# A change to a kernel

A Trainium2 kernel in raw Bass. Each change is traced through the code before it is run; then its result is given, and at the end why.

## The inputs

From the reference program:

~~~python
D_MODEL = 2048
BATCH = 1
SEQ = 256
DEPTH = 1
D_MIX = D_MODEL
D_SSM = D_MIX // 2
D_ATTN = D_MIX - D_SSM
HEAD_DIM = 64
N_HEADS = D_ATTN // HEAD_DIM
SSM_GROUP = 16
N_SSM_GROUPS = D_SSM // SSM_GROUP
SSM_STATE = 64
DILATIONS = ((128, 1), (512, 4), (2048, 16))
D_FF = ((8 * D_MODEL // 3 + 127) // 128) * 128
DT_MIN = 0.001
DT_MAX = 0.1
EPS = 1e-6
NEG_INF = -1e30
_first_inputs = first_inputs
_narrow_inputs = first_inputs
GRID_W = 64
CTX_LEN = 256
NH_A = 8
DK_A = 128
DV_A = 256
QK_A = NH_A * DK_A
V_A = NH_A * DV_A
CONV_W = 3
CHUNK = 64
M_INIT = -1e30
NH_B = 16
NKV_B = 4
HD_B = 128
Q_B = NH_B * HD_B
KV_B = NKV_B * HD_B
ROT_HALF = HD_B // 2
ROPE_THETA = 10000.0
Q_BLOCK = 128
ALPHA = (2 * DEPTH) ** 0.25
BETA = (8 * DEPTH) ** -0.25
KV_WIDTHS = (2 * QK_A, V_A, 4 * NH_A, KV_B, KV_B)
N_KV = 2 * QK_A + V_A + 4 * NH_A + 2 * KV_B
OUT_WIDTHS = (V_A, V_A, Q_B, Q_B, 2 * D_MODEL)
N_IN = N_KV + 2 * V_A + 2 * Q_B + 2 * D_MODEL
_drawn_inputs = setup_inputs
def setup_inputs(seed=0):
    out = dict(first_inputs(seed))
    for name, value in second_inputs(seed + 1).items():
        if name != "x":
            out[name + "_2"] = value
    return out
def setup_inputs(seed=0):
    import zlib
    import numpy as np
    out = dict(_drawn_inputs(seed))
    spreads = {}
    factors = {}
    for name, (base, spread) in spreads.items():
        noise = np.random.default_rng([zlib.crc32(name.encode()), seed]).standard_normal(out[name].shape)
        drawn = base * np.exp(spread * noise) if base else spread * noise
        out[name] = __import__('jax').numpy.asarray(drawn.astype(out[name].dtype))
    for name, factor in factors.items():
        out[name] = (out[name] * factor).astype(out[name].dtype)
    return out
~~~

## The kernel

This version passes the check below. Parts that the changes do not touch are left out, as marked.

~~~python
from contextlib import ExitStack
import numpy as np
import concourse.bass as bass
from concourse import mybir
F32 = mybir.dt.float32
F32R = mybir.dt.float32r
ALU = mybir.AluOpType
ACT = mybir.ActivationFunctionType
X_AXIS = mybir.AxisListType.X
P = 128
SEQ = 256
D = 2048
KT = D // P
# ... lines 14 to 19 left out
ST = 32
# ... lines 21 to 24 left out
LEAD = 4
# ... lines 26 to 29 left out
NH_B, NKV_B, HD_B = 16, 4, 128
# ... lines 31 to 38 left out
DOWN_CHUNKS = 22
# ... lines 40 to 48 left out
AT = plan()
TOTAL_CHUNKS = AT["end"][0]
class Steps:
    def __init__(self, eng, sem):
        self.eng, self.sem, self.n = eng, sem, 0
# ... lines 54 to 59 left out
def build(nc, A, out):
    ctx = ExitStack()
    with ctx:
# ... lines 63 to 72 left out
        class Region:
            def __init__(self, offset):
                self.o = offset
            def __call__(self, name, shape, dt=F32):
                t = at(name, shape, dt, offset=self.o)
                self.o += -(-4 * int(np.prod(shape[1:])) // 32) * 32
                return t
        resid = at("resid", [P, 2, D])
        act_hi = at("act_hi", [P, KT, SEQ], F32R)
        act_lo = at("act_lo", [P, KT, SEQ], F32R)
# ... lines 83 to 116 left out
        pst = ctx.enter_context(nc.psum_tensor("pst", [P, 4, BLK], F32))
        w_raw_ready = [sem(f"w_raw_ready{s}") for s in range(SLOTS)]
        w_hi_done, w_lo_done, w_used = sem("w_hi_done"), sem("w_lo_done"), sem("w_used")
        fetched = [sem("fetched_a"), sem("fetched_b")]
# ... lines 121 to 129 left out
        mod_ready = [sem("mod_ready0"), sem("mod_ready1")]
        mod_used, mod_summed, mod_added, mod_done = (sem("mod_" + n) for n in ("used", "summed", "added", "done"))
# ... lines 132 to 162 left out
        def split_ahead(eng, s0, k, i, nch, first=LEAD, last=None):
# ... lines 164 to 171 left out
        def block_product(pe, s0, c0, hi, lo, par, nch, pair, between=None, turning=None, n=BLK, halves=False, first_k=0):
            pe.wait_ge(fetched[par], pair + 1)
            for j in range(nch):
                if turning is not None:
                    turning.before_chunk(j)
                pe.wait_ge(w_lo_done, c0 + j + 1)
                slot = (s0 + j) % SLOTS
                for kk in range(2):
                    k = 2 * j + kk
                    wh = w_hi[:, slot, kk * n:(kk + 1) * n]
                    wl = w_lo[:, slot, kk * n:(kk + 1) * n]
                    for h in range(2):
                        kx = (k + first_k) % (2 * nch)
                        xh, xl = hi[:, kx, h * P:(h + 1) * P], lo[:, kx, h * P:(h + 1) * P]
                        o = acc[:, par, h, 0:n]
                        pe.matmul(o, xh, wh, start=k == 0, stop=False)
                        pe.matmul(o, xh, wl, start=False, stop=False)
                        mm = pe.matmul(o, xl, wh, start=False, stop=k == 2 * nch - 1)
                    if halves and kk == 0:
                        between()
                mm.then_inc(w_used, 1)
                if between is not None:
                    between()
# ... lines 195 to 232 left out
        def norm_mean_dve(dve, name, width=D):
# ... lines 234 to 242 left out
        def norm_dve(dve, name, width=D):
# ... lines 244 to 276 left out
        class TurnedLater:
            def __init__(self, pe, name, src, tiles_at, sources=None):
                self.pe, self.name, self.src, self.tiles_at, self.sources = pe, name, src, tiles_at, sources
                self.n = 0
            def __call__(self):
                for k in self.tiles_at.get(self.n, ()):
                    turn_pe(self.pe, self.name, self.src, k, self.sources)
                self.n += 1
# ... lines 285 to 294 left out
            def between():
                for k in tiles_at.get(n[0] - 2, ()):
                    turn(eng, name, tiles=(k,))
                n[0] += 1
# ... lines 299 to 302 left out
        class MergeLast:
            def __init__(self, pe):
                self.pe = pe
# ... lines 306 to 312 left out
        def merge_last(turn):
# ... lines 314 to 317 left out
            done = []
            return behind
        class TurnedFirst:
            def __init__(self, pe, *parts, upto=None):
                self.pe, self.tiles, self.upto = pe, [], upto
                for name, src in parts:
                    t0, c0, n, normed = turns[name]
                    self.tiles += [(name, src, t0 + k, k, c0 if normed else None) for k in range(n)]
                self.t0, self.issued = self.tiles[0][2], 0
# ... lines 327 to 345 left out
        class HaAhead:
            def __init__(self, turns):
                self.turns, self.n = turns, 0
            def __call__(self):
                j = self.n - 24
                self.n += 1
                if 0 <= j < HA_AHEAD // 2:
                    if j == 0:
                        self.turns.pe.wait_ge(gr_copied, 1)
                    self.turns.issue(2 * j + 2)
        def ha_ahead(turn, eng, n0):
            n = [0]
            def between():
                j = n[0] - n0
                n[0] += 1
                if 0 <= j < HA_AHEAD // 2:
                    turn(eng, "ha", mh_col, tiles=(2 * j, 2 * j + 1))
# ... lines 363 to 376 left out
        ROW_SLOT = (0, 0, KT // 2)
# ... lines 378 to 412 left out
        class RowsFirst:
            def __init__(self, pe, use, loaded=None, ahead=0):
                self.pe, self.use, self.loaded, self.ahead = pe, use, loaded, ahead
            def before_chunk(self, j):
                for p in range(2 * j, 2 * j + 2) if j < 2 else (4, 5) if j == 2 else (6, 7) if j == 4 else ():
# ... lines 418 to 421 left out
                    if self.ahead and p % 2 == 0:
                        self.pe.wait_ge(fetched[p // 2 % 2], AT["ffn2"][1] + 1)
# ... lines 424 to 427 left out
        class RowsAhead:
            def __init__(self, pe):
                self.pe, self.n = pe, 0
            def __call__(self):
                p = self.n - 24
                self.n += 1
                if 0 <= p < LEAD:
                    self.pe.wait_ge(fetched[p // 2], AT["w_out"][1] + 2)
                    rows_turn_pe(self.pe, 2, p)
        def rows_ahead(turned, rows, wait, n0):
            n = [0]
            def behind(eng, j):
                turned(eng, j)
                n[0] += 1
                if n0 <= n[0] < n0 + LEAD // 2:
                    if wait:
                        eng.wait_ge(w_used, AT["ffn2"][0] - 4)
# ... lines 445 to 462 left out
        class RowsLast:
            def __init__(self, pe):
                self.pe = pe
# ... lines 466 to 494 left out
        NB = 11
        LAST = D_FF - (NB - 1) * BLK
# ... lines 497 to 516 stand in the diff
                    pool.wait_ge(mod_used, 2 * n - 2)
                pool.dma_start(mod_ring[int(n >= 8 * MOD_PASSES["ffn2"])][n % 2][:].rearrange("p (k n) -> p k n", k=2),
                               cols(A["w_mod_2"], 2 * (n % 8), MOD_BLOCK[n // 8] * BLK)).then_inc(mod_ready[n % 2], 16)
        def mod_pair_dve(dve, n_use, mod, n):
            p, _, v = mod
            dve.wait_ge(mod_ready[n % 2], p * 64 + 16 * (n // 2 + 1))
            part = pst[:, 2, :]
# ... lines 524 to 529 stand in the diff
                    ins = dve.scalar_tensor_tensor(out=mod_sum[:] if k == KT - 1 else part, in0=w, scalar=c, in1=part,
                                                   op0=ALU.mult, op1=ALU.add)
                ins.then_inc(mod_used, 1)
        def mod_sum_pe(pe, p):
            pe.wait_ge(mod_used, p * 16 + 16)
            pe.wait_ge(mod_added, p + 1)
            for t in range(4):
                mm = pe.matmul(pst[:, 3, t:t + 1], mod_sum[:, t * P:(t + 1) * P], ones_col[:], start=True, stop=True)
            mm.then_inc(mod_summed, 1)
        def mod_add_dve(dve, mod):
            p, blk, v = mod
            dve.wait_ge(mod_summed, p + 1)
# ... lines 542 to 548 stand in the diff
        def width(b):
            return LAST if isinstance(b, int) and b == NB - 1 else BLK
        def load_rows(sp, j):
            q = (0, 1, None, 2, 3)[j] if j < 5 else None
            if q is not None:
# ... lines 554 to 560 stand in the diff
                            between(sp, j)
                        load_chunk(sp, s + 8 * m + j, cols(w, 2 * j, b * BLK, width(b)), c + 8 * m + j)
            ffn_iterations(sp, name, it)
            s1 = AT[name][0] + 16 * NB
            wd = w_down.rearrange("(k p) n -> p k n", p=P)
            with sp.Fori(0, 2) as i:
                for j in range(2 * DOWN_CHUNKS):
                    k, q = 2 * (j % DOWN_CHUNKS), j // DOWN_CHUNKS
# ... lines 569 to 573 left out
        def hi_tiles(act, n_use, b):
            act.wait_ge(g_turned, b + (NB * n_use + 1))
            act.activation(g_hi[:, tiles_of(b), :], turned_tiles[:, 0:width(b) // P, :], ACT.Copy).then_inc(g_hi_done, 1)
        def lo_tiles(dve, n_use, b):
            dve.wait_ge(g_hi_done, b + (NB * n_use + 1))
            dve.tensor_tensor(g_lo[:, tiles_of(b), :], turned_tiles[:, 0:width(b) // P, :],
                              g_hi[:, tiles_of(b), :].bitcast(F32), ALU.subtract).then_inc(g_lo_done, 1)
        def turn_gated(pe, n_use, b, p):
            pe.wait_ge(fetched[1], p + 2)
            pe.wait_ge(g_lo_done, b + (NB * n_use + 1))
            for t in range(width(b) // P):
                for h in range(2):
                    mm = pe.transpose(turned_tiles[:, t, h * P:(h + 1) * P],
# ... lines 587 to 593 stand in the diff
                        round_chunk(act, s + j)
                        first_step_act(act, 2 * n_use, j)
                    act.wait_ge(cn_rstd, 2 * n_use + 1)
                else:
                    split_ahead(act, s, 16, i, 16, LEAD, 8 + LEAD)
                act.wait_ge(w_used, c + 8)
                act.wait_ge(fetched[1], p + 1)
                for h in range(2):
                    ins = act.activation(silu_gate[:, h, 0:n], acc[:, 0, h, 0:n], ACT.Silu, scale=rstd[:, h:h + 1])
                ins.then_inc(fetched[0], 1)
                if not first(b):
                    hi_tiles(act, n_use, b - 1)
                split_ahead(act, s, 16, i, 16, 8 + LEAD, 16 + LEAD)
                if n_use == 0 and first(b):
                    act.wait_ge(c_loaded, 32)
                    act.activation(c_act[:], c_col[:].rearrange("p v k -> p k v"), ACT.Silu).then_inc(c_silu, 1)
                if n_use == 0 and isinstance(b, int) and b in (0, NB - 1):
                    ssm_params_act(act, int(b > 0))
# ... lines 612 to 618 stand in the diff
                        rest_chunk(dve, s + j)
                        first_step_dve(dve, 2 * n_use, j, loaded)
                    split_ahead(dve, s, 16, i, 16, 8 + LEAD, 16 + LEAD)
                    if n_use == 0:
                        dve.wait_ge(c_silu, 2)
                else:
                    for j in range(16):
# ... lines 626 to 631 stand in the diff
                dve.wait_ge(fetched[0], p + 2)
                if not first(b):
                    dve.wait_ge(g_turned, b + b0)
                for h in range(2):
# ... lines 636 to 653 stand in the diff
        down_banks = (acc[:, 0, :, :], pst[:, 2:4, :], acc[:, 1, :, :], pst[:, 0:2, :])
        def down_evacuated(eng, q, p, n_use):
            if q % 2:
                eng.wait_ge(pst_evac, 2 * n_use + (q + 1) // 2)
            else:
                eng.wait_ge(fetched[q // 2], p + NB + 2)
# ... lines 660 to 663 left out
        def cx_turn_pe(pe, h, g, p0):
# ... lines 665 to 667 left out
            if n == 0:
                pe.wait_ge(fetched[0], p0 + NB + 2)
# ... lines 670 to 690 left out
        def cx_step_dve(dve, q, j):
            if q and j == LEAD + 1:
                dve.wait_ge(*((pst_evac, 2 + q // 2) if q % 2 == 0 else (fetched[q // 2], AT["ffn2"][1] + NB + 2)))
# ... lines 694 to 708 left out
            for h, g in cx_evacuations(q, j):
# ... lines 710 to 715 left out
                dve.tensor_tensor(act_lo[:, 4 * g:4 * g + 4, h * P:(h + 1) * P], ctx_tmp[:],
                                  act_hi[:, 4 * g:4 * g + 4, h * P:(h + 1) * P].bitcast(F32), ALU.subtract).then_inc(cx_lo, 1)
                dve.wait_ge(cx_lo, 4 * h + g + 1)
        def down_pe(pe, name, n_use, chained):
            s0, p0 = AT[name]
            s1 = s0 + 16 * NB
            pe.wait_ge(g_lo_done, NB * (n_use + 1))
            for q in range(4):
                if q % 2 == 0:
                    pe.wait_ge(fetched[q // 2], p0 + NB + 1)
                for j in range(DOWN_CHUNKS):
                    if q == 0 and j == TURN_AT:
                        turn_gated(pe, n_use, NB - 1, p0 + NB - 1)
                    if q == 0 and j == DOWN_CHUNKS - 2:
                        pe.wait_ge(g_lo_done, NB * (n_use + 1) + 1)
                    if q and chained and j == TURN_AT:
# ... lines 732 to 739 stand in the diff
                        cx_turn_pe(pe, q - 1, CX_TURN_AT[q].index(j), p0)
                    if q == 1 and chained and j in (8, 12):
                        state_b_turn_pe(pe, j // 12, p0)
                    if q == 1 and chained and j == DOWN_CHUNKS - 6:
                        direct_terms_pe(pe, p0)
                    if q == 2 and chained and j == 0:
                        pe.wait_ge(direct_stored, 1)
                    pe.wait_ge(w_lo_done, s1 + DOWN_CHUNKS * q + j + 1)
# ... lines 748 to 757 left out
                    mm.then_inc(w_used, 1)
        def down_act(act, name, n_use, chained):
            s0, p0 = AT[name]
            s1 = s0 + 16 * NB
            for q in range(4):
                for j in range(LEAD, DOWN_CHUNKS + LEAD):
# ... lines 764 to 768 left out
                    elif q:
                        if j in (TURN_AT + LEAD, TURN_AT + LEAD + 1):
                            rows_hi_act(act, 1, 2 * q - 2 + j - TURN_AT - LEAD)
                        elif q == 1 and j in (13, 17):
                            state_b_store_act(act, j // 17)
        def down_dve(dve, name, n_use, chained):
# ... lines 775 to 782 stand in the diff
            for q in range(4):
                for j in range(LEAD, DOWN_CHUNKS + LEAD):
                    rest_chunk(dve, s1 + DOWN_CHUNKS * q + j)
# ... lines 786 to 794 stand in the diff
                        if j in (TURN_AT + LEAD, TURN_AT + LEAD + 1):
                            rows_lo_dve(dve, 1, 2 * q - 2 + j - TURN_AT - LEAD)
                        elif j == TURN_AT + LEAD + 2:
                            rows_stats_dve(dve, q - 1)
                        elif j == DOWN_CHUNKS and q == 1:
                            direct_terms_dve(dve)
                dve.wait_ge(w_used, s1 + DOWN_CHUNKS * (q + 1))
# ... lines 802 to 804 left out
                ins.then_inc(pst_evac if q % 2 else fetched[q // 2], 1)
                if chained:
                    dve.wait_ge(*((pst_evac, (q + 1) // 2) if q % 2 else (fetched[q // 2], p0 + NB + 2)))
# ... lines 808 to 810 left out
        def pairs(eng, name, body, unrolled=False, peeled=0):
            s0, p0, nch, nb = job(name)
# ... lines 813 to 821 left out
        def stream_sp(sp, name, w, col0, first_k=0):
# ... lines 823 to 829 left out
        def stream_pe(pe, name, between=None, turning=None, halves=False, operand=None, flip=0, first_k=0):
            nch = job(name)[2]
            x_hi, x_lo = (act_hi, act_lo) if operand is None else operands(operand)
            def body(i, s, c, p):
                for m in range(2):
                    if s + nch * m == LAST_BLOCK:
                        last_product(pe, x_hi, x_lo, m, p)
                        continue
                    block_product(pe, s + nch * m, c + nch * m, x_hi, x_lo, (m + flip) % 2, nch, p, between,
                                  turning if isinstance(i, int) and i == 0 and m == 0 else None, halves=halves, first_k=first_k)
            pairs(pe, name, body, between is not None, 0 if turning is None else 1)
        def stream_split(eng, name, fetch=None, between=None, unrolled=False, after=None, late=None):
            nch = job(name)[2]
            waiting = []
            def fetch_waiting():
                for c, args in waiting:
                    eng.wait_ge(w_used, c)
                    fetch(*args)
                del waiting[:]
            def body(i, s, c, p):
                for m in range(2):
# ... lines 851 to 868 left out
                    if fetch is not None and s + nch * m < LAST_BLOCK:
                        eng.wait_ge(w_used, c + nch * (m + 1))
# ... lines 871 to 873 left out
        def spread(step, eng, steps, *names, skip=0, parts=1, early=None, tail=0):
            chunks = sum(job(name)[2] * job(name)[3] for name in names) * parts - skip - tail
            state = [-skip, 0]
            def between():
                if early is not None:
                    early(eng, state[0] + skip)
                state[0] += 1
                while state[1] < min(state[0] * steps // chunks, steps):
                    step(eng, state[1])
                    state[1] += 1
            return between
# ... lines 885 to 889 left out
        u_t = r("u_t", [P, 8, SEQ])
# ... lines 891 to 931 left out
        tq_turned, tq_fetched = sem("tq_turned"), [sem("tq_fetched_act"), sem("tq_fetched_dve")]
        at_scores, at_max, at_probs, at_turned, at_copied, at_out, at_fetched = (
            sem("at_" + n) for n in ("scores", "max", "probs", "turned", "copied", "out", "fetched"))
        sp_act, sp_ready, sp_recip, tables_ready = (sem("sp_" + n) for n in ("act", "ready", "recip", "tables"))
        pool_steps, ssm_z = sem("pool_steps"), sem("ssm_z")
        ssm_b, ssm_b_read, ssm_s, ssm_y_done, ssm_gelu = (
            sem(n) for n in ("ssm_b", "ssm_b_read", "ssm_s", "ssm_y_done", "ssm_gelu"))
        glu_sig, glu_out = sem("glu_sig"), sem("glu_out")
        def fetch_prj(act, dst):
            def fetch(m, blk, p):
                for h in range(2):
                    ins = act.activation(dst[:, h, bass.ds(blk * BLK, BLK)], acc[:, m, h, :],
                                         ACT.Copy, scale=rstd[:, h:h + 1])
                ins.then_inc(fetched[m], 1)
# ... lines 946 to 975 stand in the diff
            if s == 0:
                for par in range(2):
                    pe.wait_ge(y_stored[par], 2)
# ... lines 979 to 1009 left out
        def attention1_step_act(act, s):
# ... lines 1011 to 1022 left out
            if 0 <= n < N_PAIRS1:
# ... lines 1024 to 1026 left out
                act.activation(probs_t[:, n % 2, :, :], pst[:, 2:4, 0:3 * P], ACT.Copy).then_inc(at_copied, 1)
# ... lines 1028 to 1237 left out
        def lam_b_store_act(act, half):
            act.wait_ge(lam_b_turned, half + 1)
            for part, b in enumerate((lb_re, lb_im)):
                act.activation(b[:, 4 * half:4 * half + 4, :], pst[:, 2 + part, :].rearrange("p (c s) -> p c s", c=4),
                               ACT.Copy).then_inc(lam_b_stored, 1)
# ... lines 1243 to 1266 left out
        def near_tables_pool(pool, steps):
            pool.wait_ge(w_used, AT["ffn1"][0] + 16 * NB + 3 * DOWN_CHUNKS + 6)
# ... lines 1269 to 1284 left out
        UNITS = ST // 2
        OUT_LAG = 1
        SSM_STEPS = UNITS + 1 + OUT_LAG
        SSM_SKIP, SSM_TAIL = 5, 4
        def ssm_input_pe(pe, u):
            if u >= 1:
                pe.wait_ge(ssm_b_read, u)
# ... lines 1292 to 1299 left out
        def ssm_output_pe(pe, c):
            pe.wait_ge(ssm_s, 2 * c + 2)
            if c >= 2:
                pe.wait_ge(ssm_gelu, c - 1)
            y = pst[:, 2 + c % 2, :]
            tiles = [(st_s[:, v // 2, :, v % 2], 4 * c + v, slice(32 * v, 32 * v + 32)) for v in range(4)]
            for s, i, j in tiles:
                pe.matmul(y[j, 0:FRAME], direct[j, 0, c, :], u_t[j, c, 0:FRAME], start=True, stop=False)
            for part, table in enumerate((cl_re, cl_im)):
                for s, i, j in tiles:
                    pe.matmul(y[j, 1:FRAME], table[:, i, :], s[:, part, 0:FRAME - 1], start=False, stop=part == 1)
            for s, i, j in tiles:
                pe.matmul(y[j, FRAME:SEQ], direct[j, 1, c, :], u_t[j, c, FRAME:SEQ], start=True, stop=False)
            for part, table in enumerate((cf_re, cf_im)):
                for s, i, j in tiles:
                    mm = pe.matmul(y[j, FRAME:SEQ], table[:, i, :], s[:, part, :], start=False, stop=part == 1)
            mm.then_inc(ssm_y_done, 2)
        def ssm_half_pe(pe, n):
            i = n // 2
            if n == 0:
                for par in range(2):
                    pe.wait_ge(tq_fetched[par], 2)
                pe.wait_ge(b_ready, 32)
                pe.wait_ge(lam_b_stored, 4)
                pe.wait_ge(lam_c_done, 2)
# ... lines 1325 to 1354 stand in the diff
                return
            if i % 4 == 0:
                dve.wait_ge(tables_ready, i // 4 + 1)
            dve.wait_ge(ssm_b, i + 1)
            if i >= 2:
                dve.wait_ge(ssm_s, i - 1)
# ... lines 1361 to 1372 left out
            dve.sem_inc(ssm_b_read, 1)
# ... lines 1374 to 1378 left out
        def ssm_steps_pool(pool, steps):
            M, A_, S = ALU.mult, ALU.add, ALU.subtract
            for i in range(UNITS):
                pool.wait_ge(ssm_z, i + 1)
                if i >= 2:
                    pool.wait_ge(ssm_y_done, i - 1)
# ... lines 1385 to 1392 left out
                steps.did(pool.tensor_tensor(o[:, 0], o[:, 0], z[:, 1], S))
                steps.did(pool.tensor_tensor(o[:, 1], o[:, 1], z[:, 0], A_))
# ... lines 1395 to 1400 stand in the diff
            dve.tensor_tensor(act_lo[:, 2 * n:2 * n + 2, :], u_t[:, 2 * n:2 * n + 2, :],
                              act_hi[:, 2 * n:2 * n + 2, :].bitcast(F32), ALU.subtract).then_inc(y_lo, 1)
        def y_turn_pe(pe):
            for par in range(2):
                pe.wait_ge(tq_fetched[par], 6)
# ... lines 1406 to 1411 left out
        def y_store(eng, par, copy):
            for h in range(2):
                eng.wait_ge(y_turned, 2 * par + h + 1)
                copy(ssm_y[:, h, par * BLK:(par + 1) * BLK], pst[:, 2 * par + h, :]).then_inc(y_stored[par], 1)
        def glu_pe(pe):
            s0, p0 = AT["glu"]
            for m in range(2):
                pe.wait_ge(fetched[m], p0 + 1)
            for m in range(2):
                if m:
                    pe.wait_ge(fetched[0], p0 + 2)
                for j in range(4):
                    if m == 0:
                        pe.wait_ge(y_lo, j + 1)
                    pe.wait_ge(w_lo_done, s0 + 4 * m + j + 1)
# ... lines 1427 to 1436 left out
                    mm.then_inc(w_used, 1)
                    for s in range(ATT1_FIRST[4 * m + j], ATT1_FIRST[4 * m + j + 1]):
                        attention1_step_pe(pe, s)
        def glu_act(act):
            s0 = AT["glu"][0]
# ... lines 1442 to 1450 left out
        def glu_dve(dve):
            s0 = AT["glu"][0]
            for j in range(8):
                for s in range(ATT1_FIRST[j], ATT1_FIRST[j + 1]):
                    attention1_step_dve(dve, s)
                    if s == ATT1_FIRST[3]:
                        dve.wait_ge(w_used, s0 + 4)
# ... lines 1458 to 1465 left out
            dve.wait_ge(w_used, s0 + 8)
            glu_bias_dve(dve, 1)
        def glu_bias_dve(dve, m):
            dve.wait_ge(row_ready, 16)
            cs = slice(m * BLK, (m + 1) * BLK)
            dve.tensor_tensor(glu_in[:, :, cs], acc[:, 1, :, :],
                              row_bglu[:, cs].unsqueeze(1).broadcast_to([P, 2, BLK]), ALU.add).then_inc(fetched[m], 1)
        def glu_sigmoid_act(act, m):
            act.wait_ge(fetched[m], AT["w_out"][1] + 1)
            o = glu_in[:, :, m * BLK:(m + 1) * BLK]
            act.activation(o, o, ACT.Sigmoid).then_inc(glu_sig, 1)
        def glu_product_dve(dve, m):
            dve.wait_ge(glu_sig, m + 1)
            for par in range(2):
                dve.wait_ge(y_stored[par], 2)
# ... lines 1481 to 1486 left out
                    turn(eng, "ssm", gains[:, 2, 0:8], tiles=left.pop(0))
            return behind
        def fetch_residual(dve):
            def fetch(m, blk, p):
                o = resid[:, :, bass.ds(blk * BLK, BLK)]
                dve.tensor_tensor(o, acc[:, m, :, :], o, ALU.add).then_inc(fetched[m], 1)
# ... lines 1493 to 1620 left out
        class UxTurns:
            def __init__(self, pe):
                self.pe, self.p = pe, 0
            def __call__(self):
                p, pe = self.p, self.pe
                self.p += 1
                if p >= UX_PAIRS:
                    return
                if p == 0:
                    pe.wait_ge(ux_ready, 2)
                    pe.wait_ge(gt_done, 1)
                if p >= 4:
                    pe.wait_ge(ux_stored, p - 3)
                for t in range(2):
                    for h in range(2):
                        mm = pe.transpose(pst[:, p % 4, t * SEQ + h * P:t * SEQ + (h + 1) * P],
                                          cen[:, h, (2 * p + t) * P:(2 * p + t + 1) * P], ident[:])
                mm.then_inc(ux_turned, 1)
        def ux_store_act(act):
            n = [0]
            def between():
                p = n[0] - 2
                n[0] += 1
                if p >= UX_PAIRS + 2:
                    act.wait_ge(w_used, AT["x_qk"][0] - 8 + p - UX_PAIRS - 1)
                    ux_hi_act(act, p - UX_PAIRS - 2)
                if not 0 <= p < UX_PAIRS:
                    return
                act.wait_ge(ux_turned, p + 1)
                for t in range(2):
                    k = 2 * p + t
                    ins = act.activation(ux_t[:, k, :], pst[:, p % 4, t * SEQ:(t + 1) * SEQ], ACT.Identity,
                                         scale=mod_col[:, KT + k, 0:1], bias=mod_col[:, k, 0:1])
                ins.then_inc(ux_stored, 1)
# ... lines 1655 to 1657 left out
            def between():
                p = n[0] - UX_PAIRS - 5
                n[0] += 1
                if p >= 0:
                    ux_lo_dve(dve, p)
# ... lines 1663 to 1671 left out
        class UxSplit:
            def __init__(self, pe):
                self.pe = pe
# ... lines 1675 to 1726 left out
        def gates_dve_scan(dve, n_use):
# ... lines 1728 to 1740 left out
            if n_use == 0:
# ... lines 1742 to 1744 left out
                for d in range(2):
                    last = 0 if d else SEQ - 1
# ... lines 1747 to 2045 left out
        def gated_dve(dve, dst, base, kind=None):
# ... lines 2047 to 2147 left out
        TURN_BANKS = (0, 2, 4, 12)
        def qk_turn_pe(pe, use, b):
            dst = qk_norm(use)[3]
            pe.wait_ge(hn_turnable, 2 * use + 2 + (2 * (b // 4) if use == 2 else 0))
            done = TURN_BANKS[use] + b
# ... lines 2153 to 2159 left out
        def qk_store_act(act, use, b):
            done = TURN_BANKS[use] + b
# ... lines 2162 to 2270 left out
        def bb_fetch(dve):
            def fetch(m, blk, p):
# ... lines 2273 to 2275 left out
                dve.tensor_tensor(o, o, g, A_).then_inc(fetched[m], 1)
            return fetch
        def gate_rows_pe(pe):
            pe.wait_ge(mod_added, N_MODS + 1)
# ... lines 2280 to 2283 left out
        def gate_rows_pool(pool):
            pool.wait_ge(gr_copied, 1)
            for k in range(KT):
                pool.wait_ge(w_used, AT["x_zb"][0] + 2 * k + 1)
                pool.dma_start(gate_row[:, k * P:(k + 1) * P],
                               gate_rows[k:k + 1, :].unsqueeze(1).broadcast_to([1, P, P])).then_inc(gr_spread, 16)
        def wo_fetch(dve):
            def fetch(m, blk, p):
# ... lines 2292 to 2298 left out
                dve.scalar_tensor_tensor(out=o, in0=o, scalar=ALPHA, in1=t, op0=M_, op1=A_).then_inc(fetched[m], 1)
                dve.wait_ge(fetched[m], p + 2)
# ... lines 2301 to 2307 left out
        def end_dve(dve):
            dve.wait_ge(ln_loaded, 32)
            tail = slice(3 * BLK, D)
            for h in range(2):
                if h:
                    dve.wait_ge(w_used, TOTAL_CHUNKS)
# ... lines 2314 to 2364 left out
        def _(act):
            act.wait_ge(consts_ready, 32)
            for j in range(LEAD):
                rows_hi_act(act, 0, j)
                round_chunk(act, j)
            ffn_act(act, "ffn1", 0)
            down_act(act, "ffn1", 0, True)
# ... lines 2372 to 2383 stand in the diff
            glu_sigmoid_act(act, 1)
            turn_act(act, "att", gains[:, 2, 8:16], dst=8, tiles=range(4, 8))
            act.wait_ge(glu_out, 2)
            norm_act(act, "ssm", ssm_y, junk_lo_ssm)
            turn_act(act, "ssm", gains[:, 2, 0:8], tiles=(0, 1))
            stream_split(act, "w_out", after=rows_ahead(ssm_turns(turn_act), rows_hi_act, True, 28), unrolled=True)
# ... lines 2390 to 2392 left out
            def store(place):
                def fetch(m, blk, p):
                    act.activation(place(blk), acc[:, m, :, :], ACT.Copy).then_inc(fetched[m], 1)
                return fetch
            def store_values(dst):
                def fetch(m, blk, p):
                    act.activation(dst[:, :, bass.ds(blk * 2, 2), 0:DV_A],
                                   acc[:, m, :, :].rearrange("p h (n v) -> p h n v", v=DV_A), ACT.Copy).then_inc(fetched[m], 1)
# ... lines 2401 to 2425 left out
        def _(dve):
            nonlocal steps
            steps = Steps(dve, dve_steps)
            dve.sem_inc(fetched[0], 1)
            dve.sem_inc(fetched[1], 1)
            dve.sem_inc(g_lo_done, 1)
            dve.sem_inc(mod_added, 1)
            dve.wait_ge(consts_ready, 32)
            for j in range(LEAD):
                rows_lo_dve(dve, 0, j)
                rest_chunk(dve, j)
            dve.memset(ones_col[:], 1.0).then_inc(c_silu, 1)
# ... lines 2438 to 2448 stand in the diff
            turn_dve(dve, "att", gains[:, 2, 8:16], dst=8, tiles=(2, 3))
            glu_product_dve(dve, 1)
            turn_dve(dve, "att", gains[:, 2, 8:16], dst=8, tiles=range(4, 8))
            norm_dve(dve, "ssm", HALF)
            turn_dve(dve, "ssm", gains[:, 2, 0:8], tiles=(0, 1))
            stream_split(dve, "w_out", fetch_residual(dve), after=rows_ahead(ssm_turns(turn_dve), rows_lo_dve, False, 29), unrolled=True)
# ... lines 2455 to 2465 left out
            stream_split(dve, "x_qk", between=spread(ctx_step_dve, dve, CTX_STEPS, "x_qk", skip=8,
                                                     early=lambda dve, n: ux_lo_dve(dve, n + LEAD)))
# ... lines 2468 to 2480 left out
            stream_split(dve, "ba", ba_fetch(dve), turned_later(dve, turn_dve, "ob", OB_AT))
            stream_split(dve, "bb", bb_fetch(dve), turned_later(dve, turn_dve, "merge", MERGE_AT))
            stream_split(dve, "wo", wo_fetch(dve), after=merge_last(turn_dve))
            end_dve(dve)
        @block.tensor
        def _(pe):
            pe.wait_ge(consts_ready, 32)
# ... lines 2488 to 2496 stand in the diff
            stream_pe(pe, "w_out", rows_ahead, turning=TurnedFirst(pe, ("att", att), ("ssm", ssm_y),
                                                       upto=(6, 8, 8, 12, 14, 16, 16, 16)),
                      first_k=8)
            ffn_pe(pe, "ffn2", 1, RowsFirst(pe, 2, ahead=LEAD))
            down_pe(pe, "ffn2", 1, False)
            pe.wait_ge(cx_lo, 8)
            stream_pe(pe, "ctx_k")
# ... lines 2504 to 2526 left out
        def _(pool):
            steps = Steps(pool, pool_steps)
            pool.wait_ge(w_used, 8)
# ... lines 2530 to 2536 left out
            pool.wait_ge(w_used, AT["w_u"][0])
# ... lines 2538 to 2541 left out
            pool.wait_ge(ssm_y_done, UNITS)
# ... lines 2543 to 2552 left out
            pool.wait_ge(w_used, AT["ffn2"][0])
            mod_loads_pool(pool, 8 * MOD_PASSES["ffn2"], 8 * N_MODS - 4)
            for h in range(2):
                if h:
                    pool.wait_ge(cx_turned, 4)
                else:
                    pool.wait_ge(g_turned, 2 * NB)
# ... lines 2560 to 2564 left out
            pool.wait_ge(mod_used, 16 * N_MODS)
# ... lines 2566 to 2574 left out
def lay_out(inputs):
# ... lines 2576 to 2615 left out
    half = HD_B // 4
# ... lines 2617 to 2643 left out
~~~

## The check

Each version is built for the chip and then run in the instruction-level simulator with its race detector on. The run must end, and the outputs must be finite and agree with the reference within bounds. A version can fail by a data race, a semaphore race, a deadlock, NaN or inf, wrong values, a read of memory that it has not written, or a refusal by the build. The simulator fills memory that was never written with NaN and refuses most reads of bytes that still belong to an earlier tile.

## Change 1, to the kernel above

~~~diff
--- before.py
+++ after.py
@@ -497,20 +497,24 @@
         MOD_PASSES = {"ffn1": 0, "ffn2": 9}
         MOD_BLOCK = tuple(range(8)) + (8,) + tuple(range(8)) + (9, 10, 11)
         N_MODS = len(MOD_BLOCK)
+        MOD_SUM_AT, MOD_ADD_AT = 2, 3
         def mod_pass(n_use, b):
-            if isinstance(b, int):
-                p = b - 1 + 9 * n_use
-                return p, MOD_BLOCK[p], 0
-            return b + (9 * n_use - 1), b - 1, 1 - n_use
+            if not isinstance(b, int):
+                return b + (9 * n_use - 1), b - 1, 1 - n_use
+            if b == 0 or (n_use == 0 and b == NB - 1):
+                return None
+            p = b - 1 + 9 * n_use
+            return p, MOD_BLOCK[p], int(p < 8)
         def ffn_iterations(eng, name, it):
             s0, p0 = AT[name]
             n_use = int(name == "ffn2")
-            it(0, s0, s0, p0, None, None)
-            with eng.Fori(1, NB - 2) as i:
-                it(i, s0, i * 16 + s0, i + p0, i, mod_pass(n_use, i))
+            for b in (0, 1):
+                it(b, s0 + 16 * b, s0 + 16 * b, p0 + b, None, mod_pass(n_use, b), None)
+            with eng.Fori(2, NB - 2) as i:
+                it(i, s0, i * 16 + s0, i + p0, i, mod_pass(n_use, i), mod_pass(n_use, i - 1))
             for b in (NB - 2, NB - 1):
                 s = s0 + 16 * b
-                it(b, s, s, p0 + b, None, mod_pass(n_use, b) if b < NB - 1 or n_use else None)
+                it(b, s, s, p0 + b, None, mod_pass(n_use, b), mod_pass(n_use, b - 1))
         def mod_loads_pool(pool, first, last):
             for n in range(first, last):
                 if n >= 2:
@@ -524,6 +528,8 @@
             for k in (2 * n, 2 * n + 1):
                 w, c = mod_ring[n_use][n % 2][:, (k % 2) * BLK:(k % 2 + 1) * BLK], c_act[:, k, v:v + 1]
                 if k == 0:
+                    if not isinstance(p, int) or p:
+                        dve.wait_ge(mod_used, p * 16)
                     ins = dve.tensor_scalar(part, w, c, None, ALU.mult)
                 else:
                     dve.wait_ge(mod_used, p * 16 + k)
@@ -542,7 +548,7 @@
             t = bass.ds(blk * 4, 4)
             dve.tensor_tensor(mod_col[:, t, v], pst[:, 3, 0:4], b_mod_col[:, t], ALU.add).then_inc(mod_added, 1)
         def mod_scale_dve(dve):
-            dve.wait_ge(mod_added, N_MODS)
+            dve.wait_ge(mod_added, N_MODS + 1)
             dve.tensor_scalar(mod_col[:, KT:2 * KT, :], mod_col[:, KT:2 * KT, :], 1.0, None, ALU.add).then_inc(mod_done, 1)
         def first(b):
             return isinstance(b, int) and b == 0
@@ -554,7 +560,7 @@
                 sp.dma_start(resid[:, :, q * BLK:(q + 1) * BLK],
                              A["x"].rearrange("(h p) d -> p h d", p=P)[:, :, q * BLK:(q + 1) * BLK]).then_inc(x_ready[q], 16)
         def ffn_sp(sp, name, w_gate, w_up, w_down, between=None):
-            def it(b, s, c, p, i, mod):
+            def it(b, s, c, p, i, mod, last):
                 for m, w in enumerate((w_gate, w_up)):
                     for j in range(8):
                         if first(b) and m == 0 and between is not None:
@@ -587,7 +593,7 @@
                                       gated[:, h, t * P:(t + 1) * P], ident[:])
             mm.then_inc(g_turned, 1)
         def ffn_act(act, name, n_use):
-            def it(b, s, c, p, i, mod):
+            def it(b, s, c, p, i, mod, last):
                 n = width(b)
                 if first(b):
                     for j in range(LEAD, 8 + LEAD):
@@ -612,7 +618,7 @@
             ffn_iterations(act, name, it)
         def ffn_dve(dve, name, n_use, loaded=None):
             b0 = NB * n_use
-            def it(b, s, c, p, i, mod):
+            def it(b, s, c, p, i, mod, last):
                 n = width(b)
                 if first(b):
                     for j in range(LEAD, 8 + LEAD):
@@ -626,6 +632,8 @@
                         split_ahead(dve, s, 16, i, 16, j + LEAD, j + LEAD + 1)
                         if j == 7:
                             lo_tiles(dve, n_use, b - 1)
+                        if last is not None and j == MOD_ADD_AT:
+                            mod_add_dve(dve, last)
                         if mod is not None and j % 2 == 0:
                             mod_pair_dve(dve, n_use, mod, j // 2)
                 dve.wait_ge(w_used, c + 16)
@@ -636,18 +644,19 @@
                     ins = dve.scalar_tensor_tensor(out=gated[:, h, 0:n], in0=acc[:, 1, h, 0:n], scalar=rstd[:, h:h + 1],
                                                    in1=silu_gate[:, h, 0:n], op0=ALU.mult, op1=ALU.mult)
                 ins.then_inc(fetched[1], 1)
-                if mod is not None:
-                    mod_add_dve(dve, mod)
             ffn_iterations(dve, name, it)
         def ffn_pe(pe, name, n_use, turning):
-            def it(b, s, c, p, i, mod):
-                block_product(pe, s, c, act_hi, act_lo, 0, 8, p, None, turning if first(b) else None, n=width(b),
-                              first_k=ROW_SLOT[2 * n_use])
+            def it(b, s, c, p, i, mod, last):
+                done = [0]
+                def between():
+                    done[0] += 1
+                    if done[0] == MOD_SUM_AT:
+                        mod_sum_pe(pe, last[0])
+                block_product(pe, s, c, act_hi, act_lo, 0, 8, p, between if last is not None else None,
+                              turning if first(b) else None, n=width(b), first_k=ROW_SLOT[2 * n_use])
                 if not first(b):
                     turn_gated(pe, n_use, b - 1, p - 1)
                 block_product(pe, s + 8, c + 8, act_hi, act_lo, 1, 8, p, None, n=width(b), first_k=ROW_SLOT[2 * n_use])
-                if mod is not None:
-                    mod_sum_pe(pe, mod[0])
             ffn_iterations(pe, name, it)
         TURN_AT = 4
         MOD_LAST_AT = tuple(range(LEAD, LEAD + 16, 2))
@@ -732,8 +741,8 @@
                         down_evacuated(pe, q - 1, p0, n_use)
                         for p in (2 * q - 2, 2 * q - 1):
                             rows_turn_pe(pe, 1, p)
-                    if not chained and q == 0 and j == DOWN_CHUNKS - 3:
-                        mod_sum_pe(pe, N_MODS - 1)
+                    if not chained and q == 0 and j in (2, DOWN_CHUNKS - 3):
+                        mod_sum_pe(pe, N_MODS - 1 - int(j == 2))
                     if q == 1 and j == 0:
                         pe.wait_ge(mod_added, N_MODS + 1 if n_use else MOD_PASSES["ffn2"] + 1)
                     if not chained and j in CX_TURN_AT[q]:
@@ -775,8 +784,6 @@
             s0, p0 = AT[name]
             s1 = s0 + 16 * NB
             last_mod = (N_MODS - 1, MOD_BLOCK[-1], 0)
-            if not chained:
-                mod_scale_dve(dve)
             if chained:
                 dve.wait_ge(sp_ready, 2)
                 dve.reciprocal(pr(T1), pr(DEN)).then_inc(sp_recip, 1)
@@ -786,9 +793,12 @@
                     if q == 0 and j == TURN_AT + LEAD:
                         lo_tiles(dve, n_use, NB - 1)
                     if not chained and q == 0 and j in MOD_LAST_AT:
+                        if j == LEAD + 4:
+                            mod_add_dve(dve, (N_MODS - 2, MOD_BLOCK[-2], 0))
                         mod_pair_dve(dve, n_use, last_mod, MOD_LAST_AT.index(j))
                     elif not chained and q == 0 and j == DOWN_CHUNKS + 1:
                         mod_add_dve(dve, last_mod)
+                        mod_scale_dve(dve)
                     if not chained:
                         cx_step_dve(dve, q, j)
                     elif q:
@@ -946,30 +956,34 @@
             return fetch
         TQ = ([(u_t, u_nat, 0, n) for n in range(4)] + [(q_t, prj, 0, n) for n in range(4)] +
               [(k_t, prj, HALF, n) for n in range(4)])
-        def turn_qku_pe(pe, first, last, after):
+        def tq_bank(n):
+            return n % 4 if n < 4 else n % 2
+        def turn_qku_pe(pe, first, last, blocks):
             for m in range(2):
-                pe.wait_ge(fetched[m], AT[after][1] + 1)
+                pe.wait_ge(fetched[m], AT["w_qkv"][1] + blocks // 2 + 1)
             for n, (dst, src, col, t) in list(enumerate(TQ))[first:last]:
                 if n >= 4:
-                    pe.wait_ge(tq_fetched[n % 2], (n - 4) // 2 + 1)
+                    pe.wait_ge(tq_fetched[n % 2], n // 2)
                 for tt in range(2):
                     for h in range(2):
                         c = col + (2 * t + tt) * P
-                        mm = pe.transpose(pst[:, n % 4, tt * SEQ + h * P:tt * SEQ + (h + 1) * P],
+                        mm = pe.transpose(pst[:, tq_bank(n), tt * SEQ + h * P:tt * SEQ + (h + 1) * P],
                                           src[:, h, c:c + P], ident[:])
                 mm.then_inc(tq_turned, 1)
         def turn_qku_fetch(eng, par, first, last, copy):
             for n, (dst, src, col, t) in enumerate(TQ):
                 if n % 2 == par and first <= n < last:
                     eng.wait_ge(tq_turned, n + 1)
-                    o, i = dst[:, 2 * t:2 * t + 2, :], pst[:, n % 4, :].rearrange("p (a t) -> p a t", a=2)
+                    if n >= 4:
+                        eng.wait_ge(ssm_s, 8 if n < 8 else 2 * n - 6)
+                    o, i = dst[:, 2 * t:2 * t + 2, :], pst[:, tq_bank(n), :].rearrange("p (a t) -> p a t", a=2)
                     if n < 4:
                         o = o.rearrange("p a (two s) -> p a s two", two=2)
                         i = i.rearrange("p a (s two) -> p a s two", two=2)
                     copy(o, i).then_inc(tq_fetched[par], 1)
         N_PAIRS1 = N_HEADS1 // 2
         ATT1_STEPS = N_PAIRS1 + 4
-        ATT1_AT = (2, 2, 2, 2, 2, 2, 1, 1)
+        ATT1_AT = (1, 2, 2, 2, 3, 3, 1, 0)
         ATT1_FIRST = tuple(sum(ATT1_AT[:j]) for j in range(9))
         ATT1_ROWS = ((0, P), (P, 3 * P))
         def attention1_step_pe(pe, s):
@@ -1325,30 +1339,59 @@
                 pe.wait_ge(direct_stored, 1)
             if n % 2 == 0 and i < UNITS:
                 ssm_input_pe(pe, i)
-            elif n % 2 and 0 <= i - 1 - OUT_LAG < UNITS and (i - OUT_LAG) % 2 == 0:
+            elif n % 2 and 0 <= i - 1 - OUT_LAG < UNITS - 1 and (i - OUT_LAG) % 2 == 0:
                 ssm_output_pe(pe, (i - 1 - OUT_LAG) // 2)
         class InputTurns:
             def __init__(self, pe):
                 self.pe = pe
             def before_chunk(self, j):
                 if 1 <= j <= 4:
-                    turn_qku_pe(self.pe, j - 1, j, "w_qkv")
+                    turn_qku_pe(self.pe, j - 1, j, 0)
         def input_turns_act(act, n):
             if n in (3, 5):
                 turn_qku_fetch(act, 0, n - 3, n - 2, lambda o, i: act.activation(o, i, ACT.Copy))
         def input_turns_dve(dve, n):
             if n in (4, 6):
                 turn_qku_fetch(dve, 1, n - 3, n - 2, dve.tensor_copy)
+        QK_AT, Y_AT, LAST_OUT_AT = 40, 44, 45
+        class BehindQkv:
+            def __init__(self, pe):
+                self.pe, self.n = pe, 0
+                self.half = spread(ssm_half_pe, pe, 2 * SSM_STEPS, "w_qkv", skip=SSM_SKIP, tail=SSM_TAIL)
+            def __call__(self):
+                self.half()
+                if self.n == LAST_OUT_AT:
+                    ssm_output_pe(self.pe, UNITS // 2 - 1)
+                if self.n >= QK_AT:
+                    n = 4 + self.n - QK_AT
+                    if n == 4:
+                        self.pe.wait_ge(ssm_b_read, UNITS)
+                    turn_qku_pe(self.pe, n, n + 1, 4)
+                self.n += 1
+        def behind_qkv(eng, par, step, early, copy, y_part):
+            n = [0]
+            ssm = spread(step, eng, SSM_STEPS, "w_qkv", skip=SSM_SKIP, early=early, tail=SSM_TAIL)
+            def between():
+                ssm()
+                if n[0] >= QK_AT:
+                    turn_qku_fetch(eng, par, 4 + n[0] - QK_AT, 5 + n[0] - QK_AT, copy)
+                if n[0] == LAST_OUT_AT and par == 0:
+                    ssm_gelu_act(eng, UNITS // 2 - 1)
+                if n[0] >= Y_AT:
+                    y_part(eng, n[0] - Y_AT)
+                n[0] += 1
+            return between
+        def ssm_gelu_act(act, c):
+            act.wait_ge(ssm_y_done, 2 * c + 2)
+            act.activation(u_t[:, c, :].rearrange("p (s two) -> p two s", two=2),
+                           pst[:, 2 + c % 2, 0:SEQ].rearrange("p (two s) -> p two s", two=2),
+                           ACT.Gelu_apprx_tanh).then_inc(ssm_gelu, 1)
         def ssm_step_act(act, i):
             if i == 4:
                 act.wait_ge(tables_ready, 4)
             o = i - 1 - OUT_LAG
-            if 0 <= o < UNITS and o % 2:
-                act.wait_ge(ssm_y_done, o + 1)
-                c = o // 2
-                act.activation(u_t[:, c, :].rearrange("p (s two) -> p two s", two=2),
-                               pst[:, 2 + c % 2, 0:SEQ].rearrange("p (two s) -> p two s", two=2),
-                               ACT.Gelu_apprx_tanh).then_inc(ssm_gelu, 1)
+            if 0 <= o < UNITS - 1 and o % 2:
+                ssm_gelu_act(act, o // 2)
         def ssm_step_dve(dve, i):
             M, A_, S = ALU.mult, ALU.add, ALU.subtract
             if i >= UNITS:
@@ -1395,6 +1438,8 @@
                 steps.settle()
                 pool.sem_inc(ssm_s, 1)
         def y_hi_act(act, n):
+            act.wait_ge(ssm_gelu, 2 * n + 2)
+            act.wait_ge(w_used, AT["glu"][0] - 8 + n + 1)
             act.activation(act_hi[:, 2 * n:2 * n + 2, :], u_t[:, 2 * n:2 * n + 2, :], ACT.Copy).then_inc(y_hi, 1)
         def y_lo_dve(dve, n):
             dve.wait_ge(y_hi, n + 1)
@@ -2372,12 +2417,7 @@
             stream_split(act, "w_u", fetch_prj(act, u_nat), after=mix_step_act)
             act.wait_ge(tables_ready, 1)
             stream_split(act, "w_qkv", fetch_prj(act, prj),
-                         spread(ssm_step_act, act, SSM_STEPS, "w_qkv", skip=SSM_SKIP, early=input_turns_act, tail=SSM_TAIL))
-            act.wait_ge(ssm_gelu, 8)
-            act.wait_ge(w_used, AT["glu"][0])
-            for n in range(4):
-                y_hi_act(act, n)
-            turn_qku_fetch(act, 0, 4, 12, lambda o, i: act.activation(o, i, ACT.Copy))
+                         behind_qkv(act, 0, ssm_step_act, input_turns_act, lambda o, i: act.activation(o, i, ACT.Copy), y_hi_act))
             y_store(act, 0, lambda o, i: act.activation(o, i, ACT.Copy))
             glu_act(act)
             turn_act(act, "att", gains[:, 2, 8:16], dst=8, tiles=range(4))
@@ -2438,11 +2478,7 @@
             ffn_dve(dve, "ffn1", 0, x_ready)
             down_dve(dve, "ffn1", 0, True)
             stream_split(dve, "w_u", after=mix_step_dve)
-            stream_split(dve, "w_qkv",
-                         between=spread(ssm_step_dve, dve, SSM_STEPS, "w_qkv", skip=SSM_SKIP, early=input_turns_dve, tail=SSM_TAIL))
-            for n in range(4):
-                y_lo_dve(dve, n)
-            turn_qku_fetch(dve, 1, 4, 12, dve.tensor_copy)
+            stream_split(dve, "w_qkv", between=behind_qkv(dve, 1, ssm_step_dve, input_turns_dve, dve.tensor_copy, y_lo_dve))
             y_store(dve, 1, dve.tensor_copy)
             dve.wait_ge(att_consts, 16)
             glu_dve(dve)
@@ -2488,9 +2524,8 @@
             ffn_pe(pe, "ffn1", 0, RowsFirst(pe, 0, x_ready))
             down_pe(pe, "ffn1", 0, True)
             stream_pe(pe, "w_u", turning=RowsLast(pe))
-            stream_pe(pe, "w_qkv", spread(ssm_half_pe, pe, 2 * SSM_STEPS, "w_qkv", skip=SSM_SKIP, tail=SSM_TAIL), InputTurns(pe))
+            stream_pe(pe, "w_qkv", BehindQkv(pe), InputTurns(pe))
             pe.wait_ge(ssm_gelu, 8)
-            turn_qku_pe(pe, 4, 12, "glu")
             y_turn_pe(pe)
             glu_pe(pe)
             rows_ahead = RowsAhead(pe)
~~~

### Trace

1. Hunks in order.
 - `mod_pass`: returns None at the ends; v for an int b becomes `int(p < 8)`.
 - `ffn_iterations`: b = 1 is peeled, `Fori(2, NB - 2)`, new argument `last`.
 - `mod_pair_dve`: new wait on `mod_used` at k = 0 (PSUM bank pst 2).
 - `mod_scale_dve`: waits for 21 and moves to the end of down q = 0.
 - `it` signatures; `mod_add_dve` moves to j = 3 of the next block; `mod_sum_pe` (pst 3) moves behind chunk 2 of the next block's gate product; pass 18 finishes inside down.
 - `turn_qku_pe/fetch`: n >= 4 uses banks 0 and 1, waits on `ssm_s`, `tq_fetched`.
 - `ATT1_AT` is redistributed.
 - The last SSM output moves to call 45; q/k turns run at calls 40 to 47, y splits at 44 to 47 of w_qkv.
 - `y_hi_act` gains two waits; the act, dve and pe main bodies lose the separate passes.

2. Pass numbers. ffn1: b = 1 gives p 0, block 0, v 1; the loop b = 2..8 gives p = b-1 = 1..7, block b-1, v 1; b = 9 gives p 8, block 8, v 0; b = 10 gives None. ffn2: b = 1 gives p 9, block 0, v 0; b = 2..8 gives p = b+8 = 10..16, blocks 1..7; b = 9 and 10 give p 17, 18, blocks 9, 10. `last` in the loop is `mod_pass(n_use, i - 1)`: at i = 2 it is p 0 (or 9), at i = 8 p 6 (or 15). At b = 9 it is p 7, v `int(7 < 8)` = 1 (in ffn2 p 16, v 0); at b = 10, p 8 or 17. Every pass is computed once and added once.

3. Is `mod_sum` overwritten before PE reads it? DVE writes it at k = 15, that is j = 14 of block b. Before that, at j = 3, `mod_add_dve(dve, last)` waits `mod_summed, p + 1`, which follows PE's matmuls. Bank 3: `pe.wait_ge(mod_added, p + 1)` needs the previous add, with the initial `sem_inc(mod_added, 1)`. Bank 2 at k = 0: the new `mod_used, p*16` orders DVE with its previous pass. Neither step touches acc, so the `start=True` in the middle of the gate accumulation clears bits of pst bank 3 only; the Trainium skill confines the zero region to the bank written.

4. Can the move deadlock? PE after chunk 2 of block b waits `mod_used` p*16+16, all issued by DVE in block b-1. DVE at j = 3 has already split chunks up to 7 of the block, so PE can get through chunks 0 and 1; the gate bank needs only `fetched[0]` from act. No cycle.

5. The end of ffn2. PE sums pass 18 at q = 0, j = 2: `mod_used` 304, reached in block 10, and `mod_added` 19, reached by p = 17 at j = 3 of block 10. DVE adds it at j = LEAD+4 = 8, while the last pass writes `mod_sum` at j = 18. PE sums pass 19 at chunk 19; DVE adds at j = 23, and then scales with 1+20 = 21 adds, equal to N_MODS + 1. The scale touches v = 0 and 1 columns after all adds. In `cx_turn_pe(pe, q - 1, ...)` the half index begins at q = 1, so consumers of the scaled columns come after j = 23 of q = 0 on DVE; act's own wait on `mod_done` is in left-out lines. For ffn1, `mod_added` 10 before q = 1 is 1 + 9 passes, met in block 10.

6. Call counts for w_qkv: 3072 columns make 6 blocks of 8 chunks, 48 calls. `spread` has 48-5-4 = 39 chunks; at call n the count is (n-4)*steps//39. PE half-step 30 (input 15) comes at call 38; half-step 31 (output 6) at 39. DVE step 15 comes at 39. Act's step 15 (gelu 6) comes at 39. Output 7 would have been half-step 35 at call 43; it is excluded by `< UNITS - 1` and issued once at call 45. Gelu 7 likewise, under `par == 0`.

7. Are banks 0 and 1 free at call 40? `self.pe.wait_ge(ssm_b_read, UNITS)` needs DVE's step 15 at its call 39, which waits for PE's input at call 38. It is met without PE's call 40. Outputs use banks `2 + c % 2`, disjoint from the turns. The input banks are in left-out lines, but the wait covers all input reads in any case.

8. Turn counts. n = 4 waits `tq_fetched[0]` >= 2 (turns 0, 2); n = 6 waits 3, so turn 4 in bank 0 is read; n = 11 waits `tq_fetched[1]` >= 5 (1, 3, 5, 7, 9). The total is 6 for each parity, what `y_turn_pe` waits for. Source blocks: `blocks // 2 + 1` = 3, meaning pairs 0 and 1 of w_qkv are in prj: q is columns 0..1023, k 1024..2047, blocks 0..3. PE has itself waited that much before chunk 40.

9. Are the destinations free? The placements of q_t and k_t are left out. The thresholds are 8 for n = 4..7, then 10, 12, 14, 16. With 2 KiB per turn this fits 1 KiB of per-unit data: k_t turn t over units 8+2t and 9+2t, released at 10+2t. That is consistent, though the layout cannot be checked here.

10. Deadlock over calls 40 to 47. Act at 40 waits PE's turn 4 behind chunk 40; the passing schedule already had act's step 3 at call 13 waiting PE's call 13, so chunk n is rounded before act's call n. DVE at 41 waits PE 41; splits run LEAD ahead of the call as in the ffn loop, the exact line here being left out. PE 42 needs act 40, PE 43 needs DVE 41, PE 46 needs act 44, PE 47 needs DVE 45. Act 45 waits PE 45 (`ssm_y_done` 16); PE 45 waits `ssm_s` 16 and gelu 6 (act calls up to 35). Pool unit 15 waits `ssm_y_done` 14, from PE 39. DVE 44 and 45 wait y_hi from act 44 and 45. Each edge goes to an equal or earlier call, with the order within call 45 being output 7, turn 9 on PE and gelu 7, y_hi 1 on act.

11. y_hi writes act_hi tiles 2n, 2n+1 while block 5 still runs. Does PE still read them? `first_k` is 0, so chunk 40+n reads k = 2n, 2n+1. The wait is `AT["glu"][0] - 8 + n + 1`, chunk 40+n consumed; `mm.then_inc(w_used, 1)` is on the last matmul of it, and matmuls complete in order by the Trainium skill. y_lo waits `y_hi, n + 1`, so act_lo follows by the same chain. u_t: gelu 2n+1 is covered by `ssm_gelu` 2n+2; n = 3 at call 47 needs 8, set at call 45.

12. Removed waits: `ssm_gelu, 8` on act becomes per n; `w_used, AT["glu"][0]` becomes per chunk; PE keeps `ssm_gelu, 8` before y_turn, so bank 3 is read before being rewritten; the whole-projection wait remains in `glu_pe` as `fetched[m], p0 + 1`.

13. ATT1_FIRST: 0,1,3,5,7,10,13,14,14; the sum stays 14. In `glu_dve` the bias point moves from s = 6 to s = 5, the first step of j = 3. PE issues steps up to 6 before its second half's wait `fetched[0], p0 + 2`, against up to 7 before: the same distance of one step. The attention waits are mostly left out, so a fixed chunk-to-step link there cannot be excluded.

14. Weighing. No printed line gives a fault. The riskiest new access is y_hi's write into act_hi during the last block, closed by the per-chunk `w_used` wait; next is the unseen placement of q_t and k_t, guarded by `ssm_s`. The forecast is that the version passes, with leftover risk of a data race there or a stall in the attention steps.

Verdict before the run: it passes the check (chance of passing: 77 in 100).

### Result

The version passed the check. It also gave the right result on a Trainium2 chip.

## Why change 1 passed

A near version failed with a data race:

~~~text
RaceCondition: Single-core race (core 0)
WRITE(pst) without proper synchronization with prior op READ(pst) which is DVE instruction #84, but this WRITE is only synchronized with DVE instructions through #83.
[cut]
~~~

From that version to this one:

~~~diff
--- before.py
+++ after.py
@@ -529,4 +529,6 @@
                 w, c = mod_ring[n_use][n % 2][:, (k % 2) * BLK:(k % 2 + 1) * BLK], c_act[:, k, v:v + 1]
                 if k == 0:
+                    if not isinstance(p, int) or p:
+                        dve.wait_ge(mod_used, p * 16)
                     ins = dve.tensor_scalar(part, w, c, None, ALU.mult)
                 else:
~~~

The place at risk was bank 2 of `pst`, where each modulation pass keeps its partial sum. At k = 15 `scalar_tensor_tensor` reads `in1=part` and writes `mod_sum`; at k = 0 of the next pass `tensor_scalar` overwrites `part`.

In the kernel before the change, `mod_add_dve(dve, mod)` stood between them, at the end of the same block. Its wait `mod_summed, p + 1` followed PE's `pe.wait_ge(mod_used, p * 16 + 16)`, so k = 15 was known complete. The change moves that add to j = 3 of the next block, while the next pass starts at j = 0, so that protection comes too late.

The added `dve.wait_ge(mod_used, p * 16)` restores it: 16 increments per pass mean that the previous read is done. Pass 0 has no predecessor.

The near version differs only by lacking this wait. Its message names a write of `pst` against the read by DVE #84, ordered only through #83. Likely #84 is a k = 15 read and #83 the k = 14 instruction, which k = 15's own wait covers; the message does not identify the writer, but the only lines that differ stand directly before the k = 0 write of `part`.

The rule comes from the message together with the one differing wait: program order on DVE did not count as synchronisation here. The near version on a chip: not run.

The trace in hindsight. The forecast was right. Step 3 decided it: "Bank 2 at k = 0: the new `mod_used, p*16` orders DVE with its previous pass". It did not say that moving the add made the wait necessary, and step 14 ranked other accesses as riskier. Left-out lines carried part of step 4 (`split_ahead`), step 5 (`CX_TURN_AT`, act's wait on `mod_done`), step 7 (input banks), step 9 (placement of `q_t` and `k_t`, an inferred unit size), step 10 (split lead) and step 13 (attention waits). The result settles these for the schedule tried: no race or stall appeared, and the separate chip run gave right values.

To carry over. When a cross-engine handshake is moved later past the start of the next pass, check whether it also ordered one engine's reuse of a PSUM accumulator, and look for a direct wait on the last read before the first overwrite.
